# A change to a kernel

A Trainium2 kernel in raw Bass. Each change is traced through the code before it is run; then its result is given, and at the end why.

## The inputs

From the reference program:

~~~python
D_MODEL = 1024
BATCH = 1
SEQ = 1024
DEPTH = 1
CHUNK = 64
POOL_WINDOWS = (2, 4, 8, 16)
POOL_GROUP = 64
D_POOL = POOL_GROUP * len(POOL_WINDOWS)
N_HEADS = 8
HEAD_DIM = 64
D_ATTN = N_HEADS * HEAD_DIM
N_PREV_CHUNKS = 8
BAND = (N_PREV_CHUNKS + 1) * CHUNK
REL_CLIP = 128
N_REL = 2 * REL_CLIP + 1
D_CONV = 256
CONV_WIDTH = 31
D_FF = 4 * D_MODEL
N_BRANCH = 3
IN_SIZES = (D_POOL, D_ATTN, D_ATTN, D_ATTN, 2 * D_CONV, N_BRANCH * D_MODEL)
IN_SPLITS = tuple(int(v) for v in np.cumsum(IN_SIZES)[:-1])
D_IN = int(sum(IN_SIZES))
ALPHA = (2.0 * DEPTH) ** 0.25
BETA = (8.0 * DEPTH) ** -0.25
LN_EPS = 1e-5
NEG_INF = -1e30
kernel_name = "hybrid_chunk_causal_pool_attn_conv_block"
_drawn_inputs = setup_inputs
def setup_inputs(seed: int = 0) -> dict:
    key = jax.random.key(seed)
    ks = jax.random.split(key, 26)
    L, D = DEPTH, D_MODEL
    def nrm(k, shape, scale):
        return jax.random.normal(k, shape, jnp.float32) * scale
    return {
        'x': nrm(ks[0], (BATCH, SEQ, D), 1.0),
        'c': nrm(ks[1], (BATCH, D), 1.0),
        'w_ada': nrm(ks[2], (L, D, 6 * D), 0.5 * D ** -0.5),
        'b_ada': nrm(ks[3], (L, 6 * D), 0.02),
        'w_in': nrm(ks[4], (L, D, D_IN), D ** -0.5),
        'b_gate': nrm(ks[5], (L, N_BRANCH * D), 0.1),
        'w_pool': nrm(ks[6], (L, len(POOL_WINDOWS), POOL_GROUP, POOL_GROUP), POOL_GROUP ** -0.5),
        'pool_scale': 1.0 + nrm(ks[7], (L, D_POOL), 0.1),
        'rel_bias': nrm(ks[8], (L, N_HEADS, N_REL), 0.1),
        'conv_w': nrm(ks[9], (L, CONV_WIDTH, D_CONV), CONV_WIDTH ** -0.5),
        'conv_b': nrm(ks[10], (L, D_CONV), 0.02),
        'conv_ln_g': 1.0 + nrm(ks[11], (L, D_CONV), 0.05),
        'conv_ln_b': nrm(ks[12], (L, D_CONV), 0.02),
        'w_br_pool': nrm(ks[13], (L, D_POOL, D), BETA * D_POOL ** -0.5),
        'w_br_attn': nrm(ks[14], (L, D_ATTN, D), BETA * D_ATTN ** -0.5),
        'w_br_conv': nrm(ks[15], (L, D_CONV, D), BETA * D_CONV ** -0.5),
        'w_o': nrm(ks[16], (L, D, D), BETA * D ** -0.5),
        'ln_mix_g': 1.0 + nrm(ks[17], (L, D), 0.05),
        'ln_mix_b': nrm(ks[18], (L, D), 0.02),
        'w_ff1': nrm(ks[19], (L, D, D_FF), D ** -0.5),
        'b_ff1': nrm(ks[20], (L, D_FF), 0.02),
        'w_ff2': nrm(ks[21], (L, D_FF, D), BETA * D_FF ** -0.5),
        'b_ff2': nrm(ks[22], (L, D), 0.02),
        'ln_ff_g': 1.0 + nrm(ks[23], (L, D), 0.05),
        'ln_ff_b': nrm(ks[24], (L, D), 0.02),
    }
def setup_inputs(seed=0):
    import zlib
    import numpy as np
    out = dict(_drawn_inputs(seed))
    spreads = {}
    factors = {'b_ada': 3.627,
     'b_gate': 8.0,
     'pool_scale': 8.0,
     'rel_bias': 31.624,
     'conv_b': 8.0,
     'conv_ln_g': 34.385,
     'conv_ln_b': 64.0,
     'w_br_attn': 3.407,
     'ln_mix_b': 2.924,
     'b_ff1': 8.0,
     'b_ff2': 8.0,
     'ln_ff_b': 2.849}
    for name, (base, spread) in spreads.items():
        noise = np.random.default_rng([zlib.crc32(name.encode()), seed]).standard_normal(out[name].shape)
        drawn = base * np.exp(spread * noise) if base else spread * noise
        out[name] = __import__('jax').numpy.asarray(drawn.astype(out[name].dtype))
    for name, factor in factors.items():
        out[name] = (out[name] * factor).astype(out[name].dtype)
    return out
~~~

## The kernel

This version passes the check below. Parts that the changes do not touch are left out, as marked.

~~~python
import concourse.bass as bass
from concourse import mybir
from contextlib import ExitStack
SEQ = 1024
D = 1024
P = 128
KT = D // P
ST = SEQ // P
HALF = 512
D_POOL, D_ATTN, D_CONV = 256, 512, 256
CHUNK, N_PREV = 64, 8
HEADS, HEAD_DIM = 8, 64
# ... lines 13 to 16 left out
D_FF = 4 * D
# ... lines 18 to 26 left out
C_GATE = C_CONV + 2 * D_CONV
R_ADA, R_GATE, R_FF1 = 0, 48, 72
R_CONVB, R_CLNG, R_CLNB, R_PSC = 104, 106, 108, 110
ROWS_A, ROWS_C = 112, 2 * TAPS
N_P1 = 6
N_GATE0 = N_P1 + 3 * PAIRS
N_FF0 = N_GATE0 + 4 * KT
PLAIN = 4
FF_BLOCKS = D_FF // P
FF_PAIRS = FF_BLOCKS // 2
FIRST_PAIR = PLAIN // 2
PRODUCTS = 7
RAWS = 4
SLOTS = 8
# ... lines 41 to 46 left out
def trunk_layer(nc, x, c, w_ada, b_ada, w_in, b_gate, w_pool, pool_scale, rel_bias, conv_w, conv_b,
# ... lines 48 to 51 left out
    KB = 1024
    base = (nc.sbuf_base + 63) // 64 * 64
    top = nc.sbuf_usable_end
    def at(name, shape, dt, offset):
        size = 4
        for n in shape[1:]:
            size *= n
        assert base + offset + size <= top, (name, base + offset + size - top)
        return nc.alloc_sbuf_tensor_at(name, shape, dt, offset=base + offset)
    act_hi = at("act_hi", [P, KT, SEQ], f32r, 0)
    act_lo = at("act_lo", [P, KT, SEQ], f32r, 32 * KB)
    mid = at("mid", [P, KT, SEQ], f32, 64 * KB)
    w_raw = [at(f"w_raw{i}", [P, KT, P], f32, (96 + 4 * i) * KB) for i in range(2)]
    w_hi = [at(f"w_hi{i}", [P, KT, P], f32r, (104 + 4 * i) * KB) for i in range(2)]
    w_lo = [at(f"w_lo{i}", [P, KT, P], f32r, (112 + 4 * i) * KB) for i in range(2)]
    X = 120 * KB
# ... lines 68 to 85 left out
    h_pad = at("h_pad", [P, 2, PAD + SEQ], f32, X + 83 * KB + 512)
    z_pool = mid[:, 0:2, :]
    w_pool_bd = at("w_pool_bd", [P, 2, P], f32, X + 92 * KB)
    sq = at("sq", [P, 2, SEQ], f32, X + 64 * KB)
    conv_sig = [at(f"conv_sig{i}", [P, SEQ], f32, X + (72 + 4 * i) * KB) for i in range(2)]
    conv_std = conv_sig[1]
    br_hi = at("br_hi", [P, KT, SEQ], f32r, X)
    br_lo = at("br_lo", [P, KT, SEQ], f32r, X + 32 * KB)
# ... lines 94 to 99 stand in the diff
    tmp = [at(f"tmp{i}", [P, D], f32, X + (84 + 4 * i) * KB) for i in range(2)]
    mix_tmp = [at(f"mix_tmp{i}", [P, D], f32, (96 + 4 * i) * KB) for i in range(2)]
    gate_mix = at("gate_mix", [P, D], f32, X + 92 * KB)
# ... lines 103 to 109 stand in the diff
    set_hi = [at(f"set_hi{i}", [P, PRODUCTS, KT // 2, P], f32r, (64 + 28 * i) * KB) for i in range(2)]
    set_lo = [at(f"set_lo{i}", [P, PRODUCTS, KT // 2, P], f32r, (78 + 28 * i) * KB) for i in range(2)]
    pair_raw = [at(f"pair_raw{i}", [P, KT, 2 * P], f32, X + (80 - 8 * i) * KB) for i in range(2)]
    s_raw = at("s_raw", [P, 4, KT // 2, P], f32, X + 64 * KB)
    p1_copy, u2, u3, u4 = (at(n, [P, HALF], f32, X + (48 + 2 * i) * KB)
                           for i, n in enumerate(("p1_copy", "u2", "u3", "u4")))
    h_buf = [at(f"h_buf{i}", [P, 2, SEQ], f32, X + (88 - 32 * i) * KB) for i in range(2)]
    def slot_at(j):
        return (64 + 12 * j) * KB if j < 2 else ((j - 2) * 12 * KB if j < 7 else X)
    w2_hi = [at(f"w2_hi{j}", [P, D], f32r, slot_at(j)) for j in range(SLOTS)]
# ... lines 120 to 138 left out
    cols = little("cols", [P, ROWS_A + ROWS_C])
# ... lines 140 to 148 left out
    bn = little("bn", [P, 12])
    mean_var = little("mean_var", [P, ST, 2])
    rstd = little("rstd", [P, ST])
# ... lines 152 to 157 stand in the diff
    out_rows = out[0].rearrange("(t p) d -> t p d", p=P)
    ada_view = w_ada[0].rearrange("(p k) n -> p k n", k=8)
    win_view = w_in[0].rearrange("(k p) n -> p k n", p=P)
    resid_rows = resid_dram.rearrange("(t p) d -> t p d", p=P)
    wff1_view = w_ff1[0].rearrange("(k p) n -> p k n", p=P)
# ... lines 163 to 165 left out
    def win_col(n):
# ... lines 167 to 170 left out
        pair, part = divmod(n - N_P1, 3)
# ... lines 172 to 174 left out
    with ExitStack() as ctx:
        ps = ctx.enter_context(nc.psum_tensor("ps", [P, 8, HALF], f32))
        def sem(name):
            return ctx.enter_context(nc.semaphore(name))
        def banks(b, n=2):
            return ps[:, b:b + n, :].rearrange("p b n -> p (b n)")
        def f(ap):
            return ap.bitcast(f32)
# ... lines 183 to 185 left out
        w_arrived = [sem(f"w_arrived{i}") for i in range(2)]
        pool_w_in, rel_in, rel_stored = sem("pool_w_in"), sem("rel_in"), sem("rel_stored")
        bias_in = [sem(f"bias_in{i}") for i in range(2)]
        row_in = [sem(f"row_in{i}") for i in range(2)]
# ... lines 190 to 198 left out
        w_hi_done, w_lo_done = sem("w_hi_done"), sem("w_lo_done")
        row_hi_done, row_lo_done = sem("row_hi_done"), sem("row_lo_done")
# ... lines 201 to 220 left out
        centred1, x2_end_done = sem("centred1"), sem("x2_end_done")
        mg_hi_done, mg_lo_done = sem("mg_hi_done"), sem("mg_lo_done")
        mix_done, mix_free, res_done, x1_done = sem("mix_done"), sem("mix_free"), sem("res_done"), sem("x1_done")
        x2t_done, x2_tmp_done, x2_hi_done, x2_lo_done = (
            sem("x2t_done"), sem("x2_tmp_done"), sem("x2_hi_done"), sem("x2_lo_done"))
        ff2b_scaled, x1_scaled, mix_scaled, y_scaled = (
            sem("ff2b_scaled"), sem("x1_scaled"), sem("mix_scaled"), sem("y_scaled"))
# ... lines 228 to 235 stand in the diff
        pair_relu, pair_sq = sem("pair_relu"), sem("pair_sq")
        k_in = [sem(f"k_in{i}") for i in range(RAWS)]
# ... lines 238 to 244 left out
        def block_used(n):
            if n < N_P1:
                return z_done, 8 + n + 1
            pair, part = divmod(n - N_P1, 3)
            return h_done, 6 * pair + 2 * part + 2
        W0_GATES = 16 * N_GATE0 // 2
        LAST = KT - 1
        N_LAST = N_GATE0 + 4 * LAST
        W0_LAST = [W0_GATES + 32 * LAST, W0_GATES + 64 * LAST]
# ... lines 254 to 259 stand in the diff
            return 3 * (p - FIRST_PAIR + 1)
        def prods_before(p):
            return PRODUCTS * (p - FIRST_PAIR)
        def posts_before(p):
            return PRODUCTS * (p - FIRST_PAIR)
        def h_before(p):
            return 2 * (p - FIRST_PAIR)
# ... lines 267 to 289 left out
        def _(sp):
            def load_block(n):
                if n >= 2:
                    sp.wait_ge(w_lo_done, n - 1)
                c0 = win_col(n)
                sp.dma_start(w_raw[n % 2][:, :, :], win_view[:, :, c0:c0 + P]).then_inc(w_arrived[n % 2], 16)
# ... lines 296 to 356 left out
            def load_branches(slot, col):
                for k0, k1, view in ((0, 2, brp_view), (2, 6, bra_view), (6, 8, brc_view)):
                    sp.dma_start(w_raw[slot][:, k0:k1, :], view[:, :, bass.ds(col, P)]).then_inc(w_arrived[slot], 16)
            sp.wait_ge(w_lo_done, N_GATE0 + 2)
            load_branches((N_GATE0 + 3) % 2, 0)
            with sp.Fori(2, KT) as j_next:
                j = j_next - 1
                first = [sp.snap(j * P + (C_GATE + b * D)) for b in range(3)]
                cut = [sp.snap(j * 4 + (N_GATE0 + b - 1)) for b in range(4)]
                for b in range(4):
                    sp.wait_ge(w_lo_done, cut[b])
                    slot = (N_GATE0 + b) % 2
                    if b < 3:
                        sp.dma_start(w_raw[slot][:, :, :], win_view[:, :, bass.ds(first[b], P)])\
                            .then_inc(w_arrived[slot], 16)
# ... lines 372 to 377 left out
            def load_row(q, src):
                sp.dma_start(row_raw[q % 2][:, :], src).then_inc(row_in[q % 2], 16)
# ... lines 380 to 382 left out
            sp.wait_ge(w_lo_done, N_LAST - 1)
            load_branches(0, LAST * P)
            for b in range(3):
                c0 = C_GATE + b * D + LAST * P
                sp.wait_ge(w_lo_done, N_LAST + b)
                sp.dma_start(w_raw[(b + 1) % 2][:, :, :], win_view[:, :, c0:c0 + P]).then_inc(w_arrived[(b + 1) % 2], 16)
            for q in range(2, KT):
                if q in (4, 7):
                    n = 0 if q == 4 else 1
                    sp.wait_ge(w_lo_done, N_FF0 + n - 1)
# ... lines 393 to 398 stand in the diff
            for i in range(ST):
                sp.wait_ge(mg_lo_done, i + 1)
# ... lines 401 to 403 left out
            def load_pair(p):
                if p < FIRST_PAIR + 2:
                    if p == FIRST_PAIR:
# ... lines 407 to 413 stand in the diff
                    .then_inc(pair_in[p % 2], 16)
            def store_plain(n):
                sp.wait_ge(sq_done, n + 1)
                sp.dma_start(h_dram[n * P:(n + 1) * P, :], h_buf[0][:, n % 2, :]).then_inc(plain_stored[n % 2], 16)
            def store_pair(p):
                for i in range(2):
                    sp.wait_ge(pair_sq, h_before(p) + 1 + i)
                    sp.dma_start(h_dram[(2 * p + i) * P:(2 * p + i + 1) * P, :], h_buf[p % 2][:, i, :])\
                        .then_inc(h_stored[p % 2], 16)
            def load_k(q):
# ... lines 424 to 440 stand in the diff
            load_pair(FIRST_PAIR + 1)
            store_plain(2)
            store_plain(3)
            for p in range(FIRST_PAIR, FF_PAIRS):
                if p + 2 < FF_PAIRS:
                    load_pair(p + 2)
                if p == FF_PAIRS - 1:
                    sp.wait_ge(set_lo_done, sets_ready(p))
                    for n in range(2):
                        sp.wait_ge(plain_stored[n], 16 * PLAIN // 2)
# ... lines 451 to 463 stand in the diff
                sp.dma_start(out_rows[t], y_tmp[t % 2][:, :]).then_inc(stored[t % 2], 16)
            for q in range(FF_BLOCKS + SLOTS, 2 * FF_BLOCKS):
                load_k(q)
# ... lines 467 to 469 left out
            for h in range(2):
                cs = slice(h * HALF, (h + 1) * HALF)
# ... lines 472 to 483 left out
        def ff_arrived(n):
            return W0_FF[n % 2] + 16 * (n // 2 + 1)
# ... lines 486 to 488 left out
        def _(pool):
# ... lines 490 to 514 left out
            def window_mean(c, half, total):
                rows = slice(64 * half, 64 * half + 64)
                first = total[rows, 0:16]
# ... lines 518 to 560 left out
            pool.wait_ge(ln_in, 32)
            for t in range(ST + 1):
                if t < ST - 1:
# ... lines 564 to 576 stand in the diff
                    nc.gpsimd.tensor_tensor(row, row, ff2_bias[:, :], ALU.add).then_inc(res_done, 1)
                    pool.wait_ge(res_done, t)
            for t in range(ST - 1):
                pool.wait_ge(y_scaled, t + 1)
                tile = y_tmp[t % 2][:, :]
                nc.gpsimd.tensor_tensor(tile, tile, ln_b2[:, :], ALU.add).then_inc(y_ready, 1)
# ... lines 583 to 598 left out
        def _(act):
            def copy(out, in_, **kw):
                return nc.scalar.activation(out, in_, ACT.Copy, **kw)
            def cut_hi(n):
                act.wait_ge(w_arrived[n % 2], arrived(n))
                if n >= 2:
                    act.wait_ge(*block_used(n - 2))
                copy(w_hi[n % 2][:, :, :], w_raw[n % 2][:, :, :]).then_inc(w_hi_done, 1)
# ... lines 607 to 642 left out
            def take_half(pair, r):
                hz = 6 * pair + r
                part, half = divmod(r, 2)
# ... lines 646 to 683 left out
            for a in range(N_STEPS + 2):
                pair, i = divmod(a, STEPS)
                if a < N_STEPS:
                    col, cs = a % (2 * STEPS), prob_cols(i)
                    act.wait_ge(biased, a + 1)
                    nc.scalar.activation(probs[a % 2][:, cs], probs[a % 2][:, cs], ACT.Exp,
                                         bias=neg_max[:, col:col + 1], scale=-1.0,
# ... lines 691 to 712 left out
                if pool_mix_unit(a) is not None:
                    t, half = divmod(pool_mix_unit(a), 2)
# ... lines 715 to 732 left out
            for t in range(2):
                act.wait_ge(cnormed, 2 if t == 1 else 1)
                nc.scalar.activation(conv_sig[t][:, :], mid[:, 6 + t, :], ACT.Sigmoid,
                                     bias=cols[:, R_CLNB + t:R_CLNB + t + 1],
# ... lines 737 to 740 left out
            def gate_sigmoid(j, b, src):
                nc.scalar.activation(gate[b][:, :], src, ACT.Sigmoid,
                                     bias=cols[:, bass.ds(j + (R_GATE + 8 * b), 1)]).then_inc(sig_done, 1)
# ... lines 744 to 754 left out
            def gate_half_step(j, b):
                act.wait_ge(g_done, j * 3 + (b + 1 - EARLY))
                if b == 0:
                    act.wait_ge(w_lo_done, j * 4 + (N_GATE0 + 2))
                gate_sigmoid(j, b, banks(2 * (b % 2)))
            def cut_hi_into(slot, count):
                act.wait_ge(w_arrived[slot], count)
                copy(w_hi[slot][:, :, :], w_raw[slot][:, :, :]).then_inc(w_hi_done, 1)
# ... lines 763 to 776 left out
            def cut_row_hi(k):
                act.wait_ge(row_in[k % 2], 16 * (k // 2 + 1))
                copy(br_hi[:, k, :], row_raw[k % 2][:, :]).then_inc(row_hi_done, 1)
            def cut_merged_hi(k):
                act.wait_ge(merged_step, 3 * (k + 1))
                copy(act_hi[:, k, :], mid[:, k, :]).then_inc(mg_hi_done, 1)
            act.wait_ge(y_done, 3 * KT)
            act.wait_ge(merged_step, 3 * LAST)
            copy(tmp[1][:, :], banks(2)).then_inc(y2_saved, 1)
# ... lines 786 to 793 left out
            cut_hi_into(0, ff_arrived(0))
# ... lines 795 to 798 left out
            gate_sigmoid(LAST, 2, banks(0))
            for k in range(1, KT):
                cut_merged_hi(k)
            cut_hi_into(1, ff_arrived(1))
# ... lines 803 to 808 stand in the diff
            def modulate(q, k_end):
                act.wait_ge(x2t_done, q + 1)
                for k in range(k_end):
                    ins = nc.scalar.activation(tmp[q % 2][:, k * P:(k + 1) * P],
                                               banks(4 + 2 * (q % 2))[:, k * P:(k + 1) * P], ACT.Identity,
                                               bias=mod[:, 24 + k:25 + k], scale=mod[:, 32 + k:33 + k])
                ins.then_inc(x2_tmp_done, 1)
            def cut_x2_hi(q):
                act.wait_ge(x2_tmp_done, q + 1)
# ... lines 818 to 823 stand in the diff
                norm(first_norm(t), t, mix_tmp[t % 2][:, :])
                if t >= 1:
# ... lines 826 to 841 left out
            act.wait_ge(x2_end_done, 1)
            cut_x2_hi(ST - 1)
            scale_residual(ST - 1)
            def finish_plain(n):
                act.wait_ge(f1_done, n + 1)
                if n == 0:
                    act.wait_ge(x2_lo_done, ST)
                    act.wait_ge(mix_free, ST)
# ... lines 850 to 857 stand in the diff
                act.wait_ge(t_added, i)
                copy(out, raw[:, :, :]).then_inc(t_hi_done, 1)
            def cut_set_hi(p):
                s = p % 2
                act.wait_ge(pair_in[s], 16 * ((p - FIRST_PAIR) // 2 + 1))
                if p == FIRST_PAIR:
                    act.wait_ge(spilled, 16 * ST)
                elif p == FIRST_PAIR + 1:
                    act.wait_ge(f1_done, PLAIN)
                    act.wait_ge(w_lo_done, N_FF0 + PLAIN)
                else:
                    act.wait_ge(prod_done, prods_before(p - 1))
                copy(set_hi[s][:, 0:2, :, :].rearrange("p i k n -> p (i k) n"), pair_raw[s][:, :, 0:P])\
                    .then_inc(set_hi_done, 1)
                copy(set_hi[s][:, 2, :, :], pair_raw[s][:, KT // 2:, P:2 * P]).then_inc(set_hi_done, 1)
            def cut_sums_hi(p):
                act.wait_ge(s_added, 4 * (p - FIRST_PAIR + 1))
                copy(set_hi[p % 2][:, 3:7, :, :], s_raw[:, :, :, :]).then_inc(set_hi_done, 1)
# ... lines 876 to 882 stand in the diff
            def finish_h(p, i):
                row, n = h_buf[p % 2][:, i, :], 2 * p + i
                act.wait_ge(post_done, posts_before(p) + 6 + i)
                nc.scalar.activation(row, row, ACT.Relu,
                                     bias=cols[:, R_FF1 + n:R_FF1 + n + 1]).then_inc(pair_relu, 1)
                act.wait_ge(pair_relu, h_before(p) + i + 1)
                nc.scalar.activation(row, row, ACT.Square).then_inc(pair_sq, 1)
            def cut_k_hi(q):
                s, rs = q % SLOTS, q % RAWS
                act.wait_ge(k_in[rs], 32 * (q // RAWS + 1))
                if q < SLOTS:
                    act.wait_ge(prod_done, prods_before(FF_PAIRS - 1 if q < 2 else FF_PAIRS))
                else:
                    act.wait_ge(k_used, q - SLOTS + 1)
# ... lines 897 to 914 stand in the diff
                save_first(p)
                if p + 1 < FF_PAIRS:
                    cut_sums_hi(p + 1)
# ... lines 918 to 921 left out
                if p + 1 == FF_PAIRS:
# ... lines 923 to 940 left out
        def _(dve):
# ... lines 942 to 946 left out
            def cut_lo(n):
                dve.wait_ge(w_hi_done, n + 1)
                nc.vector.tensor_tensor(w_lo[n % 2][:, :, :], w_raw[n % 2][:, :, :], f(w_hi[n % 2][:, :, :]),
                                        ALU.subtract).then_inc(w_lo_done, 1)
# ... lines 951 to 985 left out
            def gate_chunk(i):
                dve.wait_ge(reduced, i + 1)
                dve.wait_ge(ada_bias_in, 32)
                half = slice(i % 2 * HALF, i % 2 * HALF + HALF)
# ... lines 990 to 1025 left out
            def take_half_lo(pair, r):
                part, half = divmod(r, 2)
# ... lines 1028 to 1069 left out
            for a in range(N_STEPS + 1):
                pair, i = divmod(a, STEPS)
                if a < N_STEPS:
# ... lines 1073 to 1078 left out
                    bias = bias_rev[pair % 2][:, 0:width_of(i)][:, ::-1]
# ... lines 1080 to 1164 left out
            def cut_row_lo(k):
                dve.wait_ge(row_hi_done, k + 1)
                nc.vector.tensor_tensor(br_lo[:, k, :], row_raw[k % 2][:, :], f(br_hi[:, k, :]), ALU.subtract)\
                    .then_inc(row_lo_done, 1)
# ... lines 1169 to 1184 left out
            nc.vector.tensor_tensor(tmp[1][:, :], tmp[1][:, :], gate[2][:, :], ALU.mult).then_inc(y_used, 1)
# ... lines 1186 to 1189 left out
            def cut_x2(t):
                dve.wait_ge(x2_hi_done, t + 1)
                nc.vector.tensor_tensor(act_lo[:, :, t * P:(t + 1) * P],
                                        tmp[t % 2][:, :].rearrange("p (k s) -> p k s", s=P),
                                        f(act_hi[:, :, t * P:(t + 1) * P]), ALU.subtract).then_inc(x2_lo_done, 1)
# ... lines 1195 to 1197 left out
            def take_mix(t):
                dve.wait_ge(mix_done, t + 1)
                if t >= 2:
                    dve.wait_ge(x1_done, t - 1)
                nc.vector.tensor_tensor(mix_tmp[t % 2][:, :], banks(2 * (t % 2)), gate_mix[:, :], ALU.mult)\
                    .then_inc(mix_free, 1)
            def add_residual(t):
                row = mid[:, t, :]
                dve.wait_ge(mix_free, t + 1)
                dve.wait_ge(x_in[t], 32)
                link(nc.vector.scalar_tensor_tensor(out=row, in0=row, scalar=ALPHA, in1=mix_tmp[t % 2][:, :],
                                                    op0=ALU.mult, op1=ALU.add))
                stats(row, t)
            def second_stats(t):
                dve.wait_ge(x1_done, t + 1)
                stats(mid[:, t, :], t)
            for t in range(ST - 1):
                scratch = mix_tmp[t % 2][:, :]
                take_mix(t)
# ... lines 1217 to 1222 stand in the diff
                if t >= 1:
                    scale_bias(second_norm(t - 1), t - 1)
# ... lines 1225 to 1227 left out
            row = mid[:, t, :]
# ... lines 1229 to 1234 left out
            nc.vector.scalar_tensor_tensor(out=row, in0=row, scalar=mean_var[:, t, 0:1], in1=ln_g[:, :],
                                           op0=ALU.subtract, op1=ALU.mult).then_inc(centred1, 1)
# ... lines 1237 to 1239 left out
            nc.vector.scalar_tensor_tensor(out=row, in0=row, scalar=rstd[:, t:t + 1], in1=ln_b[:, :],
                                           op0=ALU.mult, op1=ALU.add).then_inc(x1_done, 1)
# ... lines 1242 to 1249 left out
            for k in range(KT // 2, KT):
                ins = nc.vector.tensor_scalar(tmp[t % 2][:, k * P:(k + 1) * P],
                                              banks(4 + 2 * (t % 2))[:, k * P:(k + 1) * P],
                                              mod[:, 32 + k:33 + k], mod[:, 24 + k:25 + k], ALU.mult, ALU.add)
# ... lines 1254 to 1279 stand in the diff
            def add_sums(p):
                s, n, lo, hi = p % 2, 4 * (p - FIRST_PAIR), slice(0, KT // 2), slice(KT // 2, KT)
                raw = pair_raw[s]
# ... lines 1283 to 1289 stand in the diff
                nc.vector.tensor_tensor(s_raw[:, 2], a11, a21, ALU.subtract).then_inc(s_added, 1)
                dve.wait_ge(s_added, n + 1)
                nc.vector.tensor_tensor(s_raw[:, 1], s_raw[:, 0], a11, ALU.subtract).then_inc(s_added, 1)
                dve.wait_ge(s_added, n + 3)
                nc.vector.tensor_tensor(s_raw[:, 3], a12, s_raw[:, 1], ALU.subtract).then_inc(s_added, 1)
            def cut_set_lo(p):
                s, n = p % 2, sets_ready(p - 1)
                dve.wait_ge(set_hi_done, n + 1)
                nc.vector.tensor_tensor(set_lo[s][:, 0:2, :, :].rearrange("p i k n -> p (i k) n"),
                                        pair_raw[s][:, :, 0:P],
                                        f(set_hi[s][:, 0:2, :, :]).rearrange("p i k n -> p (i k) n"),
                                        ALU.subtract).then_inc(set_lo_done, 1)
                dve.wait_ge(set_hi_done, n + 2)
                nc.vector.tensor_tensor(set_lo[s][:, 2, :, :], pair_raw[s][:, KT // 2:, P:2 * P],
                                        f(set_hi[s][:, 2, :, :]), ALU.subtract).then_inc(set_lo_done, 1)
            def cut_sums_lo(p):
                s = p % 2
                dve.wait_ge(set_hi_done, sets_ready(p))
                dve.wait_ge(s_added, 4 * (p - FIRST_PAIR + 1))
                nc.vector.tensor_tensor(set_lo[s][:, 3:7, :, :], s_raw[:, :, :, :], f(set_hi[s][:, 3:7, :, :]),
                                        ALU.subtract).then_inc(set_lo_done, 1)
            def post(p, i):
# ... lines 1312 to 1316 left out
                if i == 0:
                    dve.wait_ge(p1_saved, p - FIRST_PAIR + 1)
                elif i == 3:
                    if p < FIRST_PAIR + 2:
                        for m in range(2):
                            dve.wait_ge(plain_stored[m], 16 * PLAIN // 2)
                    else:
                        dve.wait_ge(h_stored[p % 2], 32 * ((p - FIRST_PAIR) // 2))
                dve.wait_ge(post_done, n + i)
                nc.vector.tensor_tensor(out, ps[:, prod_bank(p, prod), :], other[:, :], ALU.add).then_inc(post_done, 1)
            def scale_k(q):
                rs = q % RAWS
                dve.wait_ge(k_in[rs], 32 * (q // RAWS + 1))
                nc.vector.tensor_tensor(w2_raw[rs][:, :], w2_raw[rs][:, :], gate_ff[:, :], ALU.mult)\
                    .then_inc(w2_scaled, 1)
            def cut_k_lo(q):
                s, rs = q % SLOTS, q % RAWS
                dve.wait_ge(k_hi_done, 2 * q + 1)
                nc.vector.tensor_tensor(h_lo[s][:, :], h_raw[rs][:, :], f(h_hi[s][:, :]), ALU.subtract)
                dve.wait_ge(k_hi_done, 2 * q + 2)
# ... lines 1337 to 1349 stand in the diff
                else:
                    scale_k(0)
                    scale_k(1)
                post(p, 0)
                if p + 1 < FF_PAIRS:
                    cut_set_lo(p + 1)
                post(p, 1)
                if p + 1 < FF_PAIRS:
# ... lines 1358 to 1367 left out
            def take_tile(t):
                if t == 3:
                    dve.wait_ge(k_used, FF_BLOCKS)
# ... lines 1371 to 1381 left out
            def last_tile():
                t = ST - 1
                row, tile = resid[:, t, :], y_tmp[t % 2]
# ... lines 1385 to 1430 left out
        def _(pe):
            def product(out, parts, first, last):
                (sh, sl), (mh, ml) = parts
                nc.tensor.matmul(out, sh, mh, start=first, stop=False)
                nc.tensor.matmul(out, sh, ml, start=False, stop=False)
                return nc.tensor.matmul(out, sl, mh, start=False, stop=last)
            def act_part(k, cs):
                return act_hi[:, k, cs], act_lo[:, k, cs]
            def w_part(n, k):
                return w_hi[n % 2][:, k, :], w_lo[n % 2][:, k, :]
            def half_cols(h):
                return slice(h * HALF, (h + 1) * HALF)
# ... lines 1443 to 1450 left out
            def reduce_chunk(i):
# ... lines 1452 to 1459 left out
                else:
                    bank, first = (6, 0) if i < 4 else (7, 6)
# ... lines 1462 to 1509 left out
            def project(pair, m):
                part, r = divmod(m, 48)
                half, kk = divmod(r, 24)
# ... lines 1513 to 1542 left out
            def scores(a):
                pair, i = divmod(a, STEPS)
                s, width = pair % 2, width_of(i)
# ... lines 1546 to 1558 left out
                for part in range(parts):
                    ks = slice(first_key + part * n, first_key + (part + 1) * n)
# ... lines 1561 to 1673 left out
            pe.wait_ge(w_lo_done, N_LAST + 1)
# ... lines 1675 to 1682 left out
            for b in range(3):
                pe.wait_ge(w_lo_done, N_LAST + b + 2)
# ... lines 1685 to 1693 left out
            def transpose_x2(t):
                pe.wait_ge(normed, second_norm(t) + 1)
                if t >= 2:
                    pe.wait_ge(x2_tmp_done, t - 1)
                for k in range(KT):
                    ins = nc.tensor.transpose(banks(4 + 2 * (t % 2))[:, k * P:(k + 1) * P],
                                              tmp[t % 2][:, k * P:(k + 1) * P], ident[:, :])
                ins.then_inc(x2t_done, 1)
            for tiles in ((1, 0),) + tuple((t,) for t in range(2, ST)):
                if tiles[0] >= 2:
                    pe.wait_ge(mix_free, tiles[0] - 1)
                if tiles[0] == 2:
                    pe.wait_ge(y_used, 3 * KT)
                for k in range(KT):
                    if tiles[0] == 1:
                        pe.wait_ge(mg_lo_done, k + 1)
                        pe.wait_ge(row_lo_done, k + 1)
                    for t in sorted(tiles) if k == KT - 1 else tiles:
                        if k == 0 and t < 2:
                            pe.wait_ge(sig_done, 3 * KT - t)
                        for h in range(2):
                            cs = half_cols(h)
                            ins = product(ps[:, 2 * (t % 2) + h, :],
                                          (act_part(k, slice(t * P, (t + 1) * P)), (br_hi[:, k, cs], br_lo[:, k, cs])),
                                          k == 0, k == KT - 1)
                        if k == KT - 1:
# ... lines 1720 to 1760 stand in the diff
                before += FIRST_PAIR
                if old == 0:
                    pe.wait_ge(p1_saved, before - FIRST_PAIR + 1)
                else:
                    pe.wait_ge(post_done, posts_before(before) + (1, 4, 3, 5, 6, 7)[old - 1])
            def winograd(p):
                s = p % 2
                pe.wait_ge(set_lo_done, sets_ready(p))
                for i, (stat, hi, lo) in enumerate((
                        (0, act_hi[:, lower, early], act_lo[:, lower, early]), (4, t_hi[1], t_lo[1]),
# ... lines 1771 to 1778 stand in the diff
                                                                  (hi[:, k, :], lo[:, k, :])), k == 0, k == KT // 2 - 1)
                    ins.then_inc(prod_done, 1)
            for p in range(FIRST_PAIR, FF_PAIRS):
                winograd(p)
            def ff2(q, t, h):
                k, s, tok, cs = q % FF_BLOCKS, q % SLOTS, slice(t % 4 * P, (t % 4 + 1) * P), half_cols(h)
                return product(ps[:, tile_bank(t) + h, :],
                               ((h_hi[s][:, tok], h_lo[s][:, tok]), (w2_hi[s][:, cs], w2_lo[s][:, cs])),
                               k == 0, k == FF_BLOCKS - 1)
            GATHER = 4
            def free_tile(t):
                if t < 4:
                    pe.wait_ge(p1_saved, FF_PAIRS - FIRST_PAIR)
                    pe.wait_ge(post_done, posts_before(FF_PAIRS - 1) + (0, 4, 5, 7)[t])
                else:
                    pe.wait_ge(acc_done, t - 3)
            for part in range(2):
# ... lines 1796 to 1813 left out
                pe.wait_ge(k_lo_done, q0 + FF_BLOCKS)
# ... lines 1815 to 1850 left out
~~~

## The check

Each version is built for the chip and then run in the instruction-level simulator with its race detector on. The run must end, and the outputs must be finite and agree with the reference within bounds. A version can fail by a data race, a semaphore race, a deadlock, NaN or inf, wrong values, a read of memory that it has not written, or a refusal by the build. The simulator fills memory that was never written with NaN and refuses most reads of bytes that still belong to an earlier tile.

## Change 1, to the kernel above

~~~diff
--- before.py
+++ after.py
@@ -94,6 +94,9 @@
     gate_z = [at(f"gate_z{i}", [P, SEQ], f32, X + (92 + 4 * i) * KB) for i in range(2)]
     gate = [at(f"gate{i}", [P, SEQ], f32, X + (72 + 4 * i) * KB) for i in range(3)]
     row_raw = [at(f"row_raw{i}", [P, D], f32, X + (64 + 4 * i) * KB) for i in range(2)]
+    plain_raw = row_raw[0]
+    plain_hi = at("plain_hi", [P, KT, P], f32r, X + 68 * KB)
+    plain_lo = at("plain_lo", [P, KT, P], f32r, X + 64 * KB)
     ln_g = at("ln_g", [P, D], f32, X + 72 * KB)
     ln_b = at("ln_b", [P, D], f32, X + 76 * KB)
     ff2_bias = at("ff2_bias", [P, D], f32, X + 80 * KB)
@@ -103,7 +106,7 @@
     gate_ff = at("gate_ff", [P, D], f32, X + 96 * KB)
     t1_raw = at("t1_raw", [P, KT // 2, HALF], f32, X + 48 * KB)
     t4_raw = at("t4_raw", [P, KT // 2, HALF], f32, X + 56 * KB)
-    t3_raw = at("t3_raw", [P, KT // 2, HALF], f32, X + 64 * KB)
+    t3_raw = at("t3_raw", [P, KT // 2, HALF], f32, X + 32 * KB)
     t2_raw = at("t2_raw", [P, KT // 2, HALF], f32, X + 72 * KB)
     t_hi = [None] + [at(f"t{i + 2}_hi", [P, KT // 2, HALF], f32r, X + 16 * i * KB) for i in range(3)]
     t_lo = [None] + [at(f"t{i + 2}_lo", [P, KT // 2, HALF], f32r, X + (16 * i + 8) * KB) for i in range(3)]
@@ -152,6 +155,7 @@
     neg_mean = little("neg_mean", [P, ST])
     rel_dram = nc.dram_tensor("rel_scratch", (HEADS, 768), f32, kind="Internal").ap()
     h_dram = nc.dram_tensor("h_scratch", (D_FF, SEQ), f32, kind="Internal").ap()
+    u2_dram = nc.dram_tensor("u2_scratch", (P, KT, SEQ), f32, kind="Internal").ap()
     resid_dram = nc.dram_tensor("resid_scratch", (SEQ, D), f32, kind="Internal").ap()
     gate_dram = nc.dram_tensor("gate_scratch", (2, D), f32, kind="Internal").ap()
     x_rows = x[0].rearrange("(t p) d -> t p d", p=P)
@@ -228,8 +232,8 @@
         f1_done, relu_done, sq_done = sem("f1_done"), sem("relu_done"), sem("sq_done")
         spilled, plain_stored, h_stored = sem("spilled"), [sem(f"plain_stored{i}") for i in range(2)], \
             [sem(f"h_stored{i}") for i in range(2)]
-        u_joined, t_added, t_hi_done, t_lo_done = (
-            sem("u_joined"), sem("t_added"), sem("t_hi_done"), sem("t_lo_done"))
+        u_stored, u_in, t_added, t_hi_done, t_lo_done = (
+            [sem(f"u_stored{i}") for i in range(2)], sem("u_in"), sem("t_added"), sem("t_hi_done"), sem("t_lo_done"))
         pair_in = [sem(f"pair_in{i}") for i in range(2)]
         s_added, set_hi_done, set_lo_done = sem("s_added"), sem("set_hi_done"), sem("set_lo_done")
         prod_done, p1_saved, post_done = sem("prod_done"), sem("p1_saved"), sem("post_done")
@@ -254,6 +258,8 @@
         W0_FF = [W0_LAST[0] + 64, W0_LAST[1] + 32]
         def tile_bank(t):
             return (6, 0, 2, 4)[t % 4]
+        def plain_bank(n, h):
+            return ((0, 4), (2, 5), (1, 3), (6, 7))[n][h]
         def prod_bank(p, i):
             return (prods_before(p) + i + 4) % 8
         def sets_ready(p):
@@ -393,6 +399,8 @@
                     sp.dma_start(w_raw[n][:, :, :], wff1_view[:, :, n * P:(n + 1) * P]).then_inc(w_arrived[n], 16)
                 sp.wait_ge(row_lo_done, q - 1)
                 load_row(q, w_o[0, q * P:(q + 1) * P, :])
+            sp.wait_ge(row_lo_done, KT)
+            sp.dma_start(plain_raw[:, :], wff1_view[:, :, 2 * P:3 * P]).then_inc(row_in[0], 16)
             sp.wait_ge(y_used, 3 * KT)
             sp.dma_start(ln_g[:, :], ln_mix_g[0:1, :].partition_broadcast(P)).then_inc(ln_in, 16)
             sp.dma_start(ln_b[:, :], ln_mix_b[0:1, :].partition_broadcast(P)).then_inc(ln_in, 16)
@@ -407,7 +415,8 @@
                         sp.wait_ge(res_done, ST)
                         sp.wait_ge(x2_lo_done, ST - 1)
                     else:
-                        sp.wait_ge(t_lo_done, 2)
+                        sp.wait_ge(t_added, 4)
+                        sp.wait_ge(t_lo_done, 1)
                 else:
                     sp.wait_ge(set_lo_done, sets_ready(p - 2))
                 sp.dma_start(pair_raw[p % 2][:, :, :], wff1_view[:, :, 2 * p * P:2 * (p + 1) * P])\
@@ -424,17 +433,38 @@
                 k, cs = q % FF_BLOCKS, slice(q // FF_BLOCKS * HALF, (q // FF_BLOCKS + 1) * HALF)
                 if q >= RAWS:
                     sp.wait_ge(k_lo_done, q - RAWS + 1)
-                if q == PLAIN:
-                    for i in range(2):
-                        sp.wait_ge(h_stored[i], 32 * (FF_PAIRS - FIRST_PAIR) // 2)
+                if PLAIN <= q < FF_BLOCKS:
+                    sp.wait_ge(h_stored[k // 2 % 2], 32 * ((k // 2 - FIRST_PAIR) // 2 + 1))
                 sp.dma_start(w2_raw[q % RAWS][:, :], w_ff2[0, k * P:(k + 1) * P, :]).then_inc(k_in[q % RAWS], 16)
                 sp.dma_start(h_raw[q % RAWS][:, :], h_dram[k * P:(k + 1) * P, cs]).then_inc(k_in[q % RAWS], 16)
-            for t in range(ST):
+            def spill(t):
                 sp.wait_ge(res_done, t + 1)
                 sp.dma_start(resid_rows[t], mid[:, t, :]).then_inc(spilled, 16)
-            for n in range(2, PLAIN):
-                sp.wait_ge(w_lo_done, N_FF0 + n - 1)
-                sp.dma_start(w_raw[n % 2][:, :, :], wff1_view[:, :, n * P:(n + 1) * P]).then_inc(w_arrived[n % 2], 16)
+            def load_u(out, half, cs):
+                ks = slice(half * KT // 2, (half + 1) * KT // 2)
+                sp.dma_start(out[:, :, :], u2_dram[:, ks, cs]).then_inc(u_in, 16)
+            for q in range(ST):
+                sp.wait_ge(x2_tmp_done, q + 1)
+                if q == ST - 1:
+                    sp.wait_ge(x2_end_done, 1)
+                sp.dma_start(u2_dram[:, :, q * P:(q + 1) * P], tmp[q % 2][:, :].rearrange("p (k s) -> p k s", s=P))\
+                    .then_inc(u_stored[q % 2], 16)
+                if q >= 1:
+                    spill(q - 1)
+                if q == 5:
+                    sp.wait_ge(mix_done, ST)
+                    for i in range(2):
+                        sp.wait_ge(u_stored[i], 16 * ST // 4)
+                    load_u(t1_raw, 0, slice(0, HALF))
+                    load_u(t4_raw, 1, slice(0, HALF))
+                elif q == 6:
+                    sp.wait_ge(x1_done, ST)
+                    sp.dma_start(w_raw[1][:, :, :], wff1_view[:, :, 3 * P:4 * P]).then_inc(w_arrived[1], 16)
+            for i in range(2):
+                sp.wait_ge(u_stored[i], 16 * ST // 2)
+            load_u(t3_raw, 0, slice(HALF, SEQ))
+            load_u(t2_raw, 1, slice(HALF, SEQ))
+            spill(ST - 1)
             load_pair(FIRST_PAIR)
             store_plain(0)
             store_plain(1)
@@ -451,13 +481,15 @@
                     for q in range(RAWS):
                         load_k(q)
                 store_pair(p)
+            for q in range(RAWS, 2 * SLOTS):
+                load_k(q)
             sp.wait_ge(prod_done, prods_before(FF_PAIRS))
             sp.wait_ge(spilled, 16 * ST)
             for t in range(ST):
                 sp.dma_start(resid[:, t, :], resid_rows[t]).then_inc(resid_in, 16)
             sp.dma_start(ln_g2[:, :], ln_ff_g[0:1, :].partition_broadcast(P)).then_inc(ln_in, 16)
             sp.dma_start(ln_b2[:, :], ln_ff_b[0:1, :].partition_broadcast(P)).then_inc(ln_in, 16)
-            for q in range(RAWS, FF_BLOCKS + SLOTS):
+            for q in range(2 * SLOTS, FF_BLOCKS + SLOTS):
                 load_k(q)
             for t in range(ST // 2):
                 sp.wait_ge(y_ready, t + 1)
@@ -564,13 +596,6 @@
                     pool.wait_ge(mix_scaled, t + 1)
                     nc.gpsimd.tensor_tensor(mid[:, t, :], mix_tmp[t % 2][:, :], ln_b[:, :], ALU.add).then_inc(x1_done, 1)
                     pool.wait_ge(x1_done, t + 1)
-                if t == ST:
-                    pool.wait_ge(mix_done, ST)
-                    pool.wait_ge(x2_lo_done, ST // 2)
-                    for i, u in enumerate((t1_raw, t4_raw)):
-                        ks = slice(i * KT // 2, (i + 1) * KT // 2)
-                        nc.gpsimd.tensor_tensor(u[:, :, :], f(act_hi[:, ks, 0:HALF]), f(act_lo[:, ks, 0:HALF]), ALU.add)\
-                            .then_inc(u_joined, 1)
                 if t >= 1:
                     pool.wait_ge(x1_scaled, t)
                     row = mid[:, t - 1, :]
@@ -803,6 +828,7 @@
             def second_ln(q):
                 if q >= 2:
                     act.wait_ge(x2_lo_done, q - 1)
+                    act.wait_ge(u_stored[q % 2], 16 * (q // 2))
                 norm(second_norm(q), q, tmp[q % 2][:, :])
             def scale_residual(q):
                 copy(mid[:, q, :], mid[:, q, :], scale=ALPHA).then_inc(x1_scaled, 1)
@@ -818,6 +844,10 @@
                 copy(act_hi[:, :, q * P:(q + 1) * P], tmp[q % 2][:, :].rearrange("p (k s) -> p k s", s=P))\
                     .then_inc(x2_hi_done, 1)
             for t in range(ST - 1):
+                if t == 1:
+                    act.wait_ge(row_in[0], 16 * (KT // 2 + 1))
+                    act.wait_ge(row_lo_done, KT)
+                    copy(plain_hi[:, :, :], plain_raw[:, :].rearrange("p (k n) -> p k n", n=P)).then_inc(w_hi_done, 1)
                 take_root(first_norm(t), t)
                 if t >= 1:
                     take_root(second_norm(t - 1), t - 1)
@@ -850,8 +880,10 @@
                 if n >= 2:
                     act.wait_ge(plain_stored[n % 2], 16 * (n // 2))
                 row = h_buf[0][:, n % 2, :]
-                nc.scalar.activation(row, banks(2 * (n % 2)), ACT.Relu,
-                                     bias=cols[:, R_FF1 + n:R_FF1 + n + 1]).then_inc(relu_done, 1)
+                for h in range(2):
+                    ins = nc.scalar.activation(row[:, h * HALF:(h + 1) * HALF], ps[:, plain_bank(n, h), :], ACT.Relu,
+                                               bias=cols[:, R_FF1 + n:R_FF1 + n + 1])
+                ins.then_inc(relu_done, 1)
                 act.wait_ge(relu_done, n + 1)
                 nc.scalar.activation(row, row, ACT.Square).then_inc(sq_done, 1)
             def cut_t_hi(i, out, raw):
@@ -876,7 +908,7 @@
             def save_first(p):
                 act.wait_ge(prod_done, prods_before(p) + 1)
                 if p == FIRST_PAIR:
-                    act.wait_ge(t_lo_done, 4)
+                    act.wait_ge(t_lo_done, 2)
                 else:
                     act.wait_ge(post_done, posts_before(p - 1) + 5)
                 copy(p1_copy[:, :], ps[:, prod_bank(p, 0), :]).then_inc(p1_saved, 1)
@@ -897,18 +929,20 @@
                 copy(h_hi[s][:, :], h_raw[rs][:, :]).then_inc(k_hi_done, 1)
                 act.wait_ge(w2_scaled, q + 1)
                 copy(w2_hi[s][:, :], w2_raw[rs][:, :]).then_inc(k_hi_done, 1)
-            for n in range(2):
-                finish_plain(n)
-                cut_hi_into(n, ff_arrived(n + 2))
-            cut_t_hi(2, t_hi[2][:, :, :], t3_raw)
+            act.wait_ge(f1_done, 2)
+            cut_hi_into(1, ff_arrived(3))
+            finish_plain(0)
+            finish_plain(1)
+            cut_set_hi(FIRST_PAIR)
             cut_t_hi(3, t_hi[1][:, :, :], t2_raw)
-            cut_set_hi(FIRST_PAIR)
+            cut_sums_hi(FIRST_PAIR)
             finish_plain(2)
-            cut_sums_hi(FIRST_PAIR)
-            cut_t_hi(4, t_hi[3][:, :, :], t4_raw)
             act.wait_ge(f1_done, PLAIN)
             cut_t_hi(1, act_hi[:, 0:KT // 2, HALF:], t1_raw)
+            cut_t_hi(2, t_hi[2][:, :, :], t3_raw)
             finish_plain(3)
+            act.wait_ge(t_lo_done, 3)
+            cut_t_hi(4, t_hi[3][:, :, :], t4_raw)
             for p in range(FIRST_PAIR, FF_PAIRS):
                 if p + 1 < FF_PAIRS:
                     cut_set_hi(p + 1)
@@ -1217,6 +1251,10 @@
                 add_residual(t)
                 if t >= 1:
                     second_stats(t - 1)
+                if t == 2:
+                    dve.wait_ge(w_hi_done, N_FF0 + 3)
+                    nc.vector.tensor_tensor(plain_lo[:, :, :], plain_raw[:, :].rearrange("p (k n) -> p k n", n=P),
+                                            f(plain_hi[:, :, :]), ALU.subtract).then_inc(w_lo_done, 1)
                 if t >= 3:
                     cut_x2(t - 3)
                 scale_bias(first_norm(t), t)
@@ -1254,26 +1292,17 @@
             ins.then_inc(x2_end_done, 1)
             dve.wait_ge(x2_end_done, 1)
             cut_x2(t)
-            def cut_plain_lo(n):
-                dve.wait_ge(w_hi_done, N_FF0 + n + 1)
-                nc.vector.tensor_tensor(w_lo[n % 2][:, :, :], w_raw[n % 2][:, :, :], f(w_hi[n % 2][:, :, :]),
-                                        ALU.subtract).then_inc(w_lo_done, 1)
-            late = slice(HALF, SEQ)
-            for i, u in enumerate((t3_raw, t2_raw)):
-                ks = slice(i * KT // 2, (i + 1) * KT // 2)
-                if i == 0:
-                    dve.wait_ge(x2_lo_done, ST)
-                else:
-                    dve.wait_ge(x1_done, ST)
-                nc.vector.tensor_tensor(u[:, :, :], f(act_hi[:, ks, late]), f(act_lo[:, ks, late]), ALU.add)\
-                    .then_inc(u_joined, 1)
-            dve.wait_ge(u_joined, 4)
-            for i, (out, a, b) in enumerate(((t1_raw, t3_raw, t1_raw), (t3_raw, t2_raw, t3_raw),
-                                             (t2_raw, t2_raw, t1_raw), (t4_raw, t4_raw, t2_raw))):
+            dve.wait_ge(w_hi_done, N_FF0 + PLAIN)
+            nc.vector.tensor_tensor(w_lo[1][:, :, :], w_raw[1][:, :, :], f(w_hi[1][:, :, :]), ALU.subtract)\
+                .then_inc(w_lo_done, 1)
+            def add_t(i):
+                out, a, b = ((t1_raw, t3_raw, t1_raw), (t3_raw, t2_raw, t3_raw), (t2_raw, t2_raw, t1_raw),
+                             (t4_raw, t4_raw, t2_raw))[i]
+                dve.wait_ge(t_added, i)
                 nc.vector.tensor_tensor(out[:, :, :], a[:, :, :], b[:, :, :], ALU.subtract).then_inc(t_added, 1)
-                dve.wait_ge(t_added, i + 1)
-                if i in (1, 2):
-                    cut_plain_lo(i + 1)
+            dve.wait_ge(u_in, 64)
+            for i in range(3):
+                add_t(i)
             def cut_t_lo(i, out, raw, hi):
                 dve.wait_ge(t_hi_done, i)
                 nc.vector.tensor_tensor(out, raw[:, :, :], f(hi), ALU.subtract).then_inc(t_lo_done, 1)
@@ -1283,7 +1312,7 @@
                 a11, a12, a21, a22 = raw[:, lo, 0:P], raw[:, hi, 0:P], raw[:, lo, P:2 * P], raw[:, hi, P:2 * P]
                 dve.wait_ge(pair_in[s], 16 * ((p - FIRST_PAIR) // 2 + 1))
                 if p == FIRST_PAIR:
-                    dve.wait_ge(t_lo_done, 1)
+                    dve.wait_ge(f1_done, PLAIN - 1)
                 else:
                     dve.wait_ge(set_lo_done, sets_ready(p - 1))
                 nc.vector.tensor_tensor(s_raw[:, 0], a21, a22, ALU.add).then_inc(s_added, 1)
@@ -1337,13 +1366,14 @@
                 dve.wait_ge(w2_scaled, q + 1)
                 nc.vector.tensor_tensor(w2_lo[s][:, :], w2_raw[rs][:, :], f(w2_hi[s][:, :]), ALU.subtract)\
                     .then_inc(k_lo_done, 1)
-            cut_t_lo(1, t_lo[2][:, :, :], t3_raw, t_hi[2][:, :, :])
-            cut_t_lo(2, t_lo[1][:, :, :], t2_raw, t_hi[1][:, :, :])
             add_sums(FIRST_PAIR)
             cut_set_lo(FIRST_PAIR)
             cut_sums_lo(FIRST_PAIR)
-            cut_t_lo(3, t_lo[3][:, :, :], t4_raw, t_hi[3][:, :, :])
-            cut_t_lo(4, act_lo[:, 0:KT // 2, HALF:], t1_raw, act_hi[:, 0:KT // 2, HALF:])
+            cut_t_lo(1, t_lo[1][:, :, :], t2_raw, t_hi[1][:, :, :])
+            cut_t_lo(2, act_lo[:, 0:KT // 2, HALF:], t1_raw, act_hi[:, 0:KT // 2, HALF:])
+            cut_t_lo(3, t_lo[2][:, :, :], t3_raw, t_hi[2][:, :, :])
+            add_t(3)
+            cut_t_lo(4, t_lo[3][:, :, :], t4_raw, t_hi[3][:, :, :])
             for p in range(FIRST_PAIR, FF_PAIRS):
                 if p + 1 < FF_PAIRS:
                     add_sums(p + 1)
@@ -1720,41 +1750,38 @@
                             ins.then_inc(mix_done, 1)
                 if tiles[0] >= 2:
                     transpose_x2(tiles[0] - 2)
-            def ff1_half(t, h):
+            def plain_cols(n, h, first, width):
                 for k in range(KT):
-                    ins = product(ps[:, 2 * (t % 2) + h, :], (w_part(t, k), act_part(k, half_cols(h))),
+                    part = (plain_hi[:, k, :], plain_lo[:, k, :]) if n == 2 else w_part(n, k)
+                    ins = product(ps[:, plain_bank(n, h), first:first + width],
+                                  (part, act_part(k, slice(h * HALF + first, h * HALF + first + width))),
                                   k == 0, k == KT - 1)
                 return ins
-            def ff1_quarter(t, q):
-                cs = slice(q * HALF // 2, (q + 1) * HALF // 2)
-                for k in range(KT):
-                    ins = product(banks(2 * (t % 2))[:, cs], (w_part(t, k), act_part(k, cs)), k == 0, k == KT - 1)
-                return ins
             pe.wait_ge(x2_lo_done, ST // 2)
-            for t in range(2):
-                pe.wait_ge(w_lo_done, N_FF0 + t + 1)
-                pe.wait_ge(mix_free, ST - 1 + t)
-                ff1_half(t, 0)
-                transpose_x2(ST - 2 + t)
+            for n in range(3):
+                pe.wait_ge(w_lo_done, N_FF0 + n + 1)
+                pe.wait_ge(mix_free, ST - 1 + n % 2)
+                plain_cols(n, 0, 0, HALF)
+                if n != 1:
+                    transpose_x2(ST - 2 + n // 2)
             for q in (2, 3):
                 pe.wait_ge(x2_lo_done, 2 * (q + 1))
-                for t in range(2):
-                    ins = ff1_quarter(t, q)
+                for n in range(2):
+                    ins = plain_cols(n, 1, (q - 2) * HALF // 2, HALF // 2)
                     if q == 3:
                         ins.then_inc(f1_done, 1)
-            for t in range(2, PLAIN):
-                pe.wait_ge(w_lo_done, N_FF0 + t + 1)
-                pe.wait_ge(relu_done, t - 1)
-                ff1_half(t, 0)
-                ff1_half(t, 1).then_inc(f1_done, 1)
+            plain_cols(2, 1, 0, HALF).then_inc(f1_done, 1)
+            pe.wait_ge(w_lo_done, N_FF0 + PLAIN)
+            for h in range(2):
+                ins = plain_cols(3, h, 0, HALF)
+            ins.then_inc(f1_done, 1)
             lower, upper = slice(0, KT // 2), slice(KT // 2, KT)
             early, late = slice(0, HALF), slice(HALF, SEQ)
             def bank_read(p, i):
                 if prods_before(p) + i < 8:
-                    if i == 0 and p == FIRST_PAIR:
-                        pe.wait_ge(x2_tmp_done, ST)
-                        pe.wait_ge(x2_end_done, 1)
-                    elif i == 4:
+                    if i < 2 and p == FIRST_PAIR:
+                        pe.wait_ge(relu_done, i + 1)
+                    elif i == 2:
                         pe.wait_ge(relu_done, PLAIN)
                     return
                 before, old = divmod(prods_before(p) + i - 8, PRODUCTS)
@@ -1771,8 +1798,8 @@
                         (3, act_hi[:, lower, late], act_lo[:, lower, late]), (5, t_hi[2], t_lo[2]),
                         (1, act_hi[:, upper, early], act_lo[:, upper, early]),
                         (6, act_hi[:, upper, late], act_lo[:, upper, late]), (2, t_hi[3], t_lo[3]))):
-                    if p == FIRST_PAIR and i in (1, 2):
-                        pe.wait_ge(t_lo_done, 2 * i)
+                    if p == FIRST_PAIR and i in (1, 2, 3, 6):
+                        pe.wait_ge(t_lo_done, min(i, 4))
                     bank_read(p, i)
                     for k in range(KT // 2):
                         ins = product(ps[:, prod_bank(p, i), :], ((set_hi[s][:, stat, k, :], set_lo[s][:, stat, k, :]),
~~~

### Trace

1. Hunks in order.
 - Allocation: `plain_raw = row_raw[0]` (X+64K), `plain_hi` X+68K, `plain_lo` X+64K; `t3_raw` moves from X+64K to X+32K.
 - `u2_dram` is added. `u_joined` goes; `u_stored[2]` and `u_in` come. `plain_bank` maps blocks 0 to 3 to banks (0,4), (2,5), (1,3), (6,7).
 - SP: load of block 2 into `plain_raw`, new waits in `load_pair`, split `h_stored` waits, the `u2_dram` store/reload loop with spills inside, block 3 load, `load_k` reordered.
 - Pool: joins removed.
 - ACT: `second_ln` wait, `plain_hi` cut, two-half Relu, `save_first` wait, new tail order.
 - DVE: `plain_lo` cut, joins removed, `add_t`, new order.
 - PE: `plain_cols`, new bank and `t_lo_done` waits.

2. Block 2 weights. Rows 0, 2, 4, 6 bring `row_in[0]` to 64, and the new load makes 80. ACT waits 16*(4+1) = 80. The DMA waits `row_lo_done` 8, so both readers of `row_raw[0]` are done. `plain_hi` lies on `row_raw[1]`, and ACT also waits `row_lo_done` 8. `plain_lo` equals `plain_raw` byte for byte; the subtraction reads and writes the same element positions after `w_hi_done` N_FF0+3, with 4-byte data of identical shape and two inputs, so no 2-port split applies. Later `s_raw` (X+64 to X+72) covers both; `add_sums` waits `f1_done` 3, reached by block 2's last product. Closed.

3. Block 3. `w_raw[1]` at 100K lies on `mix_tmp[1]`; the load waits `x1_done` 8. `ff_arrived(3)` is W0_FF[1]+32, the next load after block 1's. `w_hi[1]` is rewritten after `f1_done` 2, when block 1 is finished. Closed.

4. Can SP's wait `u_stored[i]` 32 at q=5 be met by mixed increments? Semaphore 0 takes q=0, 2, 4, 6. The store of q=4 follows `x2_tmp_done` 5, which follows `second_ln(4)`, which waited `act.wait_ge(u_stored[q % 2], 16 * (q // 2))` = 32. So 32 stands before q=4 is issued, and the same holds for q=5 on semaphore 1. Tiles 0 to 3 are in DRAM before the first reload. The second reload waits 64 on both, all four stores each. Closed.

5. Does SP's loop deadlock? At q=5 `mix_done` 8 precedes `transpose_x2(5)` in PE's queue, and SP already waited for `x2_tmp_done` 6. At q=6 `x1_done` 8 needs tile 7's mix and residual; `second_ln(6)` needs `u_stored[0]` 48, from q=4, already issued. No cycle appears in the printed lines.

6. T buffers. `t1_raw` X+48 and `t4_raw` X+56 cover `br_lo`; their loads wait `mix_done` 8. `t3_raw` X+32 and `t2_raw` X+72 load later; `t2_raw` covers `ln_g` and `ln_b`, whose readers lead to `x1_done` 8, waited at q=6. `add_t` 0, 1, 2 wait `u_in` 64. `cut_t_hi(3, t2)` gets its `t_added` 3. `t_hi_done` 1 to 4 are t2, t1, t3, t4, as the lo cuts expect. `t4_hi` at X+32 covers `t3_raw`; ACT waits `t_lo_done` 3. `pair_raw[1]` at X+72 waits `t_added` 4 and `t_lo_done` 1, the last two readers of `t2_raw`. `p1_copy` at X+48 waits `t_lo_done` 2, the last reader of `t1_raw`. PE waits 1, 2, 3, 4 at products 1, 2, 3, 6, which match. Closed.

7. PSUM. Mix tiles 6 and 7 use banks 0/1 and 2/3, covered by `mix_free` 7, 8, 7 for blocks 0, 1, 2. Block 0's second half writes bank 4 at q=2, behind `x2_lo_done` 6, while tile 6's transposes sit in banks 4 and 5. The closing order would be ACT's `modulate(6)` before the norm that releases `transpose_x2(7)`. ACT is strict FIFO, but the calls are in left-out lines; this stays unsettled and no fault is charged. Block 3 in banks 6/7 follows `x2_lo_done` 8. The two quarter groups in one bank run one after the other, so the second start flag clears bits of a finished group only. Products 0, 1, 2 take banks 4, 5, 6 and wait `relu_done` 1, 2, 4. Closed.

8. Who still reads `tmp` when its bytes are reused? The new DMA reads `tmp[q % 2][:, :]`. For q=0 to 5 the next writer is `second_ln(q+2)`, with its `u_stored` wait (16, 16, 32, 32, 48, 48). q=6 and q=7 have no such successor. `tmp[0]` is X+84 to X+88, next covered by `pair_raw[0]` (X+80 to X+88); SP waited `u_stored` 64 before `load_pair(FIRST_PAIR)`, so that closes.

9. `tmp[1]` is X+88 to X+92. `h_buf[0]` starts at X+88, and `h_buf[0][:, 0, :]` is 4 KiB: the same bytes. Its first writer is `finish_plain(0)`: `row = h_buf[0][:, n % 2, :]`, Relu into `row`. Its waits are `f1_done` 1, `x2_lo_done` 8, `mix_free` 8; the preceding ACT waits are `f1_done` 2 and `w_arrived[1]`. Does any imply that the q=7 DMA finished reading?
 - `x2_lo_done` 8 and `f1_done` 2 come from ACT's hi cut, DVE's lo cut and PE's products. None waits `u_stored`.
 - `w_arrived[1]` comes from a DMA issued at q=6, before the q=7 store. The Trainium skill's DMA page says completion is not FIFO per issuing engine, and this one was issued earlier anyway.
 - `mix_free` 8 is older still.
 - DVE's `dve.wait_ge(u_in, 64)` would carry it, but comes after `cut_x2` and the block 3 cut, and ACT waits for neither `t_added` nor anything after it before `finish_plain(0)`.
 - ACT's `spilled` wait sits in `cut_set_hi(FIRST_PAIR)`, after both `finish_plain` calls.
 So the q=7 store's read of `tmp[1]` and the Relu write are unordered. Both start from `x2_end_done` 1 along separate paths. Before the change no DMA read `tmp[1]`, and `x2_lo_done` 8 covered all its readers.

10. Remaining places. `load_k` for q=4 to 31 waits `h_stored[k // 2 % 2]`: k=4 gives 32, k=31 gives 32*7, the full count. Pair 4's stores cannot help reach 32, since `post` for p=4 waits `h_stored` 32 before writing `h_buf`. `load_k` up to 15 needs `k_lo_done` 12, which needs `k_used` 4 from the first products; no printed line there waits for `resid`. Finishing block 2 waits `plain_stored[0]` 16, stored after `load_pair(2)`, whose waits do not need it.

11. Weighing. Arithmetic, bank map and semaphore totals agree. The one fault found is step 9: the last `u2_dram` store reads `tmp[1]` while `finish_plain(0)` may write the same bytes as `h_buf[0]` row 0. By time the DMA would probably finish first, as PE has two 256-column passes of 24 matmuls to run, but nothing enforces it. A detector that follows ordering should report it on any schedule. The forecast is a data race; the remaining doubt is whether near-certain timing lets it through.

Verdict before the run: it fails with a data race (chance of passing: 17 in 100).

### Result

The version failed with a data race.

~~~text
RaceCondition: Single-core race (core 0)
WRITE(h_buf0_133) without proper synchronization with prior op READ(tmp1_107) that updates u_stored1 to 64, but this WRITE only waited on u_stored1 >= 48. The prior op is SDMA packets on HWDGE queue of SP (qSPDynamicHW) engines 0,1,2,3,4,5,6,7,8,9,10,11,12,13,14,15 (#154 on engine 0).
Prior Instruction I-444 :  SP DMACopy wait:S[x2_end_done]>=1 out=[dt.float32@u2_scratch_set+896:[[1024, 1024], [1, 1], [1, 128]]] in=[dt.float32@tmp1_107_set:[[1024, 128], [128, 8], [1, 128]]] queue=qSPDynamicHW mode=Copy oob_is_err=True cce_op=AluOpType.bypass single_packet=False ant_dge_precooked=False  update:S[u_stored1]+=16
Current Instruction I-2022 : ACT Activation wait:S[mix_free]>=8 out=[dt.float32@h_buf0_133_set:[[2048, 128], [1, 512]]] in=[dt.float32@ps_set:[[4096, 128], [1, 512]], dt.float32@cols_181_set+72:[[174, 128], [1, 1]], 1, 0] func=ActivationFunctionType.Relu 
~~~

## Trying a fix

Step 9 found this fault. READ(tmp1_107) is the q=7 store, bringing `u_stored1` to 64; WRITE(h_buf0_133) is `finish_plain(0)`, whose engine had waited only for 48, in `second_ln(7)`. The Relu must wait for 64; row 1 lies outside `tmp[1]`.

~~~diff
--- before.py
+++ after.py
@@ -878,4 +878,5 @@
                     act.wait_ge(x2_lo_done, ST)
                     act.wait_ge(mix_free, ST)
+                    act.wait_ge(u_stored[1], 16 * ST // 2)
                 if n >= 2:
                     act.wait_ge(plain_stored[n % 2], 16 * (n // 2))
~~~

Four stores on `u_stored[1]` total 64, so the new wait covers the q=7 read before either Relu half writes row 0. SP reaches that store through `x2_tmp_done` 8, `x2_end_done` 1 and `x1_done` 8, none of which needs `finish_plain(0)`, so no cycle is expected. `tmp[0]` is already guarded by SP's own wait. The remaining doubt is a hidden second fault, chiefly step 7's reuse of bank 4 and the earlier `load_k` calls. Chance of passing: 88 in 100.

The patched version passed the check.

The run confirms that the added wait closes the reported race and adds no deadlock, though the patched version was not run on a chip. It cures the fault: ACT's first write into the shared bytes now follows the read. It gives up only the overlap of that store with `finish_plain(0)` and `finish_plain(1)`, since `cut_set_hi(FIRST_PAIR)` already followed the store through `spilled`, and the change stays whole. The bank 4 and `load_k` doubts raised in the forecast brought no failure.

## Why change 1 failed

The deciding rule comes from the Trainium skill's DMA page: only the full completion count shows that a DMA has finished. Before the change only compute engines read these bytes there, and `x2_lo_done` 8 covered them. A chip is open to the same overwrite, which would put Relu output into `u2_dram` and so into the T operands; PE's 48 matmuls between take time but do not order the write after the read.

The trace in hindsight. The forecast of a data race was right, and step 9 decided it, with step 8 isolating q = 6 and q = 7. Recounted and holding: the `second_ln` waits 16, 16, 32, 32, 48, 48; 80 on `row_in[0]`; 32*7 on `h_stored`; `k_lo_done` 12 with `k_used` 4; two passes of 24 matmuls. The result settles that the race is reported despite the PE work in between. The patched version, with only the wait added, also settles within the simulator step 7's open doubt on bank 4 against tile 6's transposes. Step 7 leaned on left-out calls and charged nothing; the order behind those banks is still not printed.

To carry over. When a new DMA reads a rotating buffer, list the next writer of those bytes after each trip. The last trips have no rotating successor, so a compute instruction that writes any other tensor at that address needs, for an SP DMA as here, a wait that proves the DMA complete, its own or one that it inherits.
